# A change to a kernel

A Trainium2 kernel in Tile. Each change is traced through the code before it is run; then its result is given, and at the end why.

## The inputs

From the reference program:

~~~python
D_MODEL = 1024
BATCH = 1
SEQ = 512
DEPTH = 1
GROUP_HEADS = 4
HEAD_DIM = 64
GROUP_WIDTH = GROUP_HEADS * HEAD_DIM
N_GROUPS = 4
D_MIX = N_GROUPS * GROUP_WIDTH
IN_SIZES = (GROUP_WIDTH, GROUP_WIDTH, GROUP_WIDTH, GROUP_WIDTH, GROUP_HEADS, GROUP_HEADS, GROUP_WIDTH, GROUP_WIDTH, GROUP_WIDTH, GROUP_WIDTH, GROUP_WIDTH, GROUP_WIDTH, GROUP_WIDTH, GROUP_WIDTH, GROUP_WIDTH, GROUP_WIDTH)
N_IN = sum(IN_SIZES)
MLSTM_F_OFFSET = 4 * GROUP_WIDTH + GROUP_HEADS
MLSTM_CHUNK = 64
HGRN_CHUNK = 64
SCONV_WIDTH = 3
MOBA_BLOCK = 256
MOBA_TOPK = 3
MOBA_QCHUNK = 32
REL_BUCKETS = 32
REL_MAX_DIST = 128
N_MEM = 256
CROSS_HEADS = 4
CROSS_HEAD_DIM = 128
CROSS_WIDTH = CROSS_HEADS * CROSS_HEAD_DIM
D_FF = 2816
FFN_CONV_WIDTH = 3
RMS_EPS = 1e-6
NEG_BIG = -1e30
DEPTH_2 = 2
A_Q_HEADS = 8
A_KV_HEADS = 2
A_GROUP = A_Q_HEADS // A_KV_HEADS
A_WINDOW = 128
A_BLOCK = 128
B_HEADS = 8
GRID_W = 64
NA_KH = 8
NA_KW = 16
RET_HEADS = 8
RET_DK = D_MODEL // RET_HEADS
RET_CHUNK = 128
def setup_inputs(seed=0):
    out = dict(first_inputs(seed))
    for name, value in second_inputs(seed + 1).items():
        if name != "x":
            out[name + "_2"] = value
    return out
def setup_inputs(seed=0):
    import zlib
    import numpy as np
    out = dict(_drawn_inputs(seed))
    spreads = {}
    factors = {'mlstm_norm': 3.037,
     'hgrn_norm': 2.92,
     'ffn_conv_b': 8.0,
     'attn_norm_e_2': 8.0,
     'q_norm_a_2': 8.0,
     'k_norm_a_2': 8.0,
     'sink_a_2': 6.083,
     'q_norm_b_2': 8.0,
     'k_norm_b_2': 8.0,
     'rpb_b_2': 8.0,
     'ret_norm_o_2': 4.645,
     'ret_gn_o_2': 8.0,
     'mlp_norm_2': 3.254}
    for name, (base, spread) in spreads.items():
        noise = np.random.default_rng([zlib.crc32(name.encode()), seed]).standard_normal(out[name].shape)
        drawn = base * np.exp(spread * noise) if base else spread * noise
        out[name] = jnp.asarray(drawn.astype(out[name].dtype))
    for name, factor in factors.items():
        out[name] = (out[name] * factor).astype(out[name].dtype)
    return out
~~~

## The kernel

This version passes the check below. Parts that the changes do not touch are left out, as marked.

~~~python
import math
import numpy as np
import concourse.bass as bass
import concourse.tile as tile
from concourse import mybir
F32 = mybir.dt.float32
F32R = mybir.dt.float32r
I32 = mybir.dt.int32
AF = mybir.ActivationFunctionType
ALU = mybir.AluOpType
PSUM = bass.MemoryType.PSUM
T = 512
D = 1024
NK = D // 128
RMS_EPS = 1e-6
GN_EPS = 1e-5
# ... lines 17 to 22 left out
BAND_Q = [(0, 256), (0, 384), (128, 384), (256, 256)]
CAUSAL_K = [(0, 512), (128, 384), (256, 256), (384, 128)]
BAND_K = [(0, 256), (0, 384), (128, 384), (256, 256)]
def _offsets(blocks):
    off, n = [], 0
    for _, w in blocks:
        off.append(n)
        n += w
    return off
_IN = {n: 256 * i for i, n in enumerate(["m_q", "m_k", "m_v", "m_o"])}
_IN.update({"gates": 1024})
_IN.update({n: 1032 + 256 * i for i, n in enumerate(
# ... lines 35 to 41 stand in the diff
        ("norm_cross_post", 8), ("norm_ffn_pre", 8), ("norm_ffn_post", 8), ("attn_norm_e_2", 8),
        ("mlp_norm_0", 8), ("mlp_norm_1", 8), ("ret_norm_o_2", 8), ("b_in", 22),
        ("mlstm_norm", 2), ("hgrn_norm", 2), ("sconv_w", 6), ("ffn_conv_w", 3 * NFF),
        ("ffn_conv_b", NFF), ("q_norm_a_2", 1), ("k_norm_a_2", 1), ("q_norm_b_2", 1),
        ("k_norm_b_2", 1), ("sink_a_2", 8), ("ret_gn_o_2", 16), ("decay_fwd_o_2", 8),
# ... lines 47 to 56 left out
    for cols in groups:
# ... lines 58 to 68 left out
def layout(inp):
# ... lines 70 to 73 left out
    w_in, b_in = f["w_in"][0], f["b_in"][0]
    fm = [slice(_IN[g] + 128 * j, _IN[g] + 128 * (j + 1)) for g in FM_GROUPS for j in range(2)]
# ... lines 76 to 98 left out
    a["w_out_e"] = _pack_w(f["w_out_e_2"][0][rows], _tiles(0, 8))
# ... lines 100 to 165 left out
class Kernel:
    def __init__(self, tc, A, out, stop=None):
        self.tc, self.nc, self.A, self.out, self.stop = tc, tc.nc, A, out, stop
# ... lines 169 to 173 left out
    def tl(self, pool, shape, dt, tag, bufs):
        return pool.tile(shape, dt, name=self.nm(tag + "_"), tag=tag, bufs=bufs)
    def s(self):
        return self.tl(self.pa, [128, T], F32, "s", self.n_s)
    def m(self):
        return self.tl(self.pa, [128, T], F32, "m", 14)
    def ps(self, tag="acc", shape=(128, T)):
        return self.tl(self.pp, list(shape), F32, tag, {"acc": 3, "sc": 2, "pt": 2, "o": 1}[tag])
    def vec(self, name, j=0):
        c = Vecs.START[name] + j
        return self.vecs[:, c:c + 1]
    def f(self, r):
        return r.bitcast(F32)
    def mm3(self, ps, lhs, rhs, start, stop):
        (lh, ll), (rh, rl) = lhs, rhs
        mm = self.nc.tensor.matmul
        mm(ps, lhsT=lh, rhs=rh, start=start, stop=False, skip_group_check=True)
        mm(ps, lhsT=lh, rhs=rl, start=False, stop=False, skip_group_check=True)
        self.last_mm = mm(ps, lhsT=ll, rhs=rh, start=False, stop=stop, skip_group_check=True).ins
    def split(self, hi, lo, src, scale=None, bias=None):
# ... lines 194 to 203 left out
    def rsqrt(self, out, v, n, eps, tmp=None):
        nc = self.nc
        t = self.s()[:, :out.shape[-1]] if tmp is None else tmp
        t = t[:out.shape[0]]
        bias = {RMS_EPS: self.eps_col[:, 0:1], GN_EPS: self.eps_col[:, 1:2], 0.0: 0.0}[eps]
        nc.scalar.activation(out, v, AF.Ln, scale=1.0 / n, bias=bias)
        nc.scalar.activation(out, out, AF.Exp, scale=-0.5)
        nc.vector.scalar_tensor_tensor(t, out, -0.5 / n, out, op0=ALU.mult, op1=ALU.mult)
        nc.vector.scalar_tensor_tensor(t, v, n * eps, t, op0=ALU.add, op1=ALU.mult)
        nc.vector.scalar_tensor_tensor(out, t, 1.5, out, op0=ALU.add, op1=ALU.mult)
    def weight(self, name, g, cols, k0=0, kn=None):
# ... lines 215 to 218 left out
        wh, wl = [], []
# ... lines 220 to 231 left out
    def gemm(self, name, g, xs, n=T, order=None):
        xh, xl = xs
        wh, wl = self.weight(name, g, 128, 0, len(xh))
        ps = self.ps()
        order = order or list(range(len(xh)))
        for k in order:
            self.mm3(ps[:, :n], (wh[k], wl[k]), (xh[k][:, :n], xl[k][:, :n]), k == order[0], k == order[-1])
        return ps
    def gemm_group(self, name, gs, xs, tags):
        xh, xl = xs
        n, nb = len(xh), (len(gs) + 1) // 2
# ... lines 243 to 245 left out
        def mm(c, u, w, k):
            self.mm3(out(c, u), (w[0][k % 8], w[1][k % 8]), (xh[k][:, halves[c]], xl[k][:, halves[c]]),
                     k == 0 and u % 2 == 0, k == n - 1)
# ... lines 249 to 255 left out
        w = [self.weight(name, g, 128, last, n - last) for g in gs]
        yield
        for c in range(2):
            for k in range(last, n):
                for u in range(len(gs)):
                    mm(c, u, w[u], k)
            yield [(out(c, u), halves[c]) for u in range(len(gs))]
# ... lines 263 to 274 stand in the diff
        if first:
            nc.scalar.activation(acc[:, :n], src, AF.Square)
        else:
            q = self.s()
            nc.scalar.activation(q[:, :n], src, AF.Square)
            nc.vector.tensor_tensor(acc[:, :n], acc[:, :n], q[:, :n], op=ALU.add)
    def total(self, acc, n=T, mat=None):
        ps = self.ps("pt")
        self.nc.tensor.matmul(ps[:, :n], lhsT=self.ones if mat is None else mat, rhs=acc[:, :n], start=True, stop=True)
        return ps
    def rstd_of(self, X, n=T, r=None):
        acc = self.s()
        for k in range(len(X)):
            self.sq_acc(acc, X[k][:, :n], k == 0)
        if r is None:
            r = self.tl(self.pt, [128, T], F32, "rstd", 1)
        self.rsqrt(r[:, :n], self.total(acc, n)[:, :n], D, RMS_EPS)
        return r, acc
    def rstd_col(self, acc, ntok=4):
        ps = self.ps("pt")
        for j in range(ntok):
            self.nc.tensor.matmul(ps[:, j:j + 1], lhsT=acc[:, 128 * j:128 * j + 128], rhs=self.ones[:, :1],
                                  start=True, stop=True)
        r = self.tl(self.pt, [128, 4], F32, "rcol", 2)
        t = self.tl(self.pt, [128, 4], F32, "rcolt", 2)
        self.rsqrt(r[:, :ntok], ps[:, :ntok], D, RMS_EPS, tmp=t[:, :ntok])
        return r
    def xtile(self):
        return self.tl(self.px, [128, T], F32R, "x", 16)
    def gained(self, X, gain, n=T, mul=None):
        xh, xl = [], []
# ... lines 306 to 316 left out
    def softmax(self, q, k, V, e, qblk, kblk, bias, sink, y, evac):
# ... lines 318 to 320 left out
        P = self.tl(self.pa, [128, 1280], F32, "P", self.n_p)
        st = self.tl(self.pt, [128, 20], F32, "st", 6)
        mx, nm, sm, rs, es = (st[:, 4 * i:4 * i + 4] for i in range(5))
        for i, (c0, w) in enumerate(qblk):
            ps = self.ps("sc")
            qs = slice(128 * i, 128 * i + 128)
            self.mm3(ps[:, :w], (q[0][pr, qs], q[1][pr, qs]),
                     (k[0][pr, c0:c0 + w], k[1][pr, c0:c0 + w]), True, True)
            nc.vector.tensor_tensor_reduce(P[:, qo[i]:qo[i] + w], ps[:, :w], bias(i), 1.0,
                                           -3e38 if sink is None else sink, ALU.add, ALU.max, mx[:, i:i + 1])
        nc.vector.tensor_scalar(nm, mx, -1.0, None, op0=ALU.mult)
        if sink is not None:
            nc.scalar.activation(es, nm, AF.Exp, bias=sink)
# ... lines 334 to 346 stand in the diff
            pt = self.ps("pt")
            for c in range(0, w, 128):
                i = (t0 + c) // 128
                at = qo[i] + 128 * j - qblk[i][0]
# ... lines 351 to 356 stand in the diff
            sl = slice(ko[j], ko[j] + w)
            self.mm3(o[:64, t0:t0 + w], V(j), (Ph[:, sl], Pl[:, sl]), first, True)
            first = False
        evac(y[pr], o[:64])
        yield
    def values(self, nh, ones=False):
        t = []
        for i in range(2):
            n = nh * 96 if ones else nh * 64
            v = self.tl(self.pa, [128, 4, n], F32R, "v" + str(n), 2 if ones else 4)
            if ones:
                m = self.f(v).rearrange("p j (a c) -> p j a c", c=192)[:, :, :, 64:128]
                self.nc.gpsimd.memset(m, 1.0 - i)
            t.append(v)
        return t
# ... lines 372 to 382 left out
    def vat(V, h):
        return lambda j: tuple(v[:, j, 64 * h:64 * h + 64] for v in V)
    def run(self):
        tc, nc, A = self.tc, self.nc, self.A
        from contextlib import ExitStack
        with ExitStack() as ctx:
# ... lines 389 to 394 left out
            self.X = []
            for k in range(NK):
                x = self.pc.tile([128, T], F32, name=f"X{k}")
                self.X.append(x)
# ... lines 399 to 405 stand in the diff
            nc.vector.memset(self.ones, 1.0)
            self.eps_col = self.pc.tile([128, 2], F32, name="eps")
            nc.vector.memset(self.eps_col[:, 0:1], RMS_EPS)
            nc.vector.memset(self.eps_col[:, 1:2], GN_EPS)
            for i, step in enumerate((self.mixer, self.ffn, self.even,
# ... lines 411 to 416 left out
    def residual(self, m, ps, mul=None):
        nc = self.nc
        if mul is None:
            nc.vector.tensor_tensor(self.X[m], self.X[m], ps, op=ALU.add)
        else:
            t = self.s()
            nc.vector.tensor_tensor(t, ps, mul, op=ALU.mult)
            nc.vector.tensor_tensor(self.X[m], self.X[m], t, op=ALU.add)
    def out_post(self, name, ys, gain, nxt, first, hold, order=None):
        nc = self.nc
        acc, r = self.s(), self.s()
        acc2 = self.tl(self.pt, [128, T], F32, "acc2", 1)
        hg = [hold() for _ in range(NK)]
        r2 = self.tl(self.pt, [128, T], F32, "rstd", 1)
        halves = [slice(0, 256), slice(256, 512)]
        def evac(tiles):
            for m, ps, c in tiles:
                self.sq_acc(acc[:, c], ps, m == 0)
            for m, ps, c in tiles:
                nc.scalar.activation(hg[m][:, c], ps, AF.Identity, scale=self.vec(gain, m))
# ... lines 437 to 444 left out
        def squares(c, eng):
            for m in range(NK):
# ... lines 447 to 450 left out
                elif m > 1:
                    eng.tensor_tensor(acc2[:, c], acc2[:, c], q, op=ALU.add)
        A, B = halves
        split = list(range(NK - 3, NK))
        self.run_ahead([(lambda m=m: self.gemm(name, m, ys, order=order),
                         lambda ps, m=m: evac([(m, ps, slice(0, T))])) for m in range(NK - 3)])
        last = self.gemm_group(name, split, ys, ("acc", "acc", "acc", "o"))
        next(last)
# ... lines 459 to 465 stand in the diff
        evac([(m, *t) for m, t in zip(split, tail)])
        norm(B)
        got = [next(gen)]
        squares(A, nc.gpsimd)
        update(B)
        got.append(next(gen))
        done = self.last_mm
        squares(B, nc.vector)
        got = list(zip(*got)) + [[(self.gemm(first, 3, xs), slice(0, T))]]
        tot = []
# ... lines 476 to 489 left out
    def run_ahead(self, jobs):
        got = None
        for gemm, use in jobs:
            ps = gemm()
            if got:
                got()
            got = lambda use=use, ps=ps: use(ps)
        got()
    def mixer(self):
# ... lines 499 to 507 stand in the diff
                nc.scalar.dma_start(t, bass.AP(tensor=b.tensor, offset=b.offset + c, ap=[[0, 128], [1, n]]))
                return t
            def fm(group, j):
                ps = self.gemm("w_in_fm", FM_TILE[group, j], xs)
                return ps, self.vec("b_in", FM_TILE[group, j])
            def qk(group, j, scale=None):
                ps, bias = fm(group, j)
                h, l = (self.tl(pa, [128, T], F32R, "qk", 8) for _ in range(2))
                if scale is None:
                    self.split(h, l, ps, bias=bias)
                else:
                    t = self.s()
                    nc.vector.tensor_scalar(t, ps, bias, scale, op0=ALU.add, op1=ALU.mult)
# ... lines 521 to 552 stand in the diff
    def softplus(self, out, z):
        nc = self.nc
        nc.scalar.activation(out, z, AF.Abs)
        nc.scalar.activation(out, out, AF.Exp, scale=-1.0)
        nc.scalar.activation(out, out, AF.Ln, bias=1.0)
    def logsig(self, out, z):
# ... lines 559 to 565 stand in the diff
            t = self.s()
# ... lines 567 to 572 stand in the diff
            return z
        def silu(u):
            t = self.s()
            self.sigmoid(t, u)
            nc.vector.tensor_tensor(u, u, t, op=ALU.mult)
        ko = _offsets(CAUSAL_K)
        for a in range(2):
            z = proj("h_f", a)
            gk, g = self.m(), self.m()
# ... lines 582 to 585 left out
            nc.scalar.activation(k, gk, AF.Exp)
            nc.vector.tensor_tensor(gk, gk, g, op=ALU.subtract)
            ng = self.tl(self.pt, [128, 4], F32, "ng", 2)
            nc.vector.tensor_scalar(ng[:, :3], g[:, 127:384:128], -1.0, None, op0=ALU.mult)
            yield
            q = proj("h_q", a)
# ... lines 592 to 620 stand in the diff
                    pr = slice(64 * e, 64 * e + 64)
                    ps = self.ps("sc")
                    if L < 128:
# ... lines 624 to 630 stand in the diff
                            nc.vector.tensor_tensor(d3, p3, msk, op=ALU.mult)
                        else:
                            nc.vector.copy_predicated(d3, msk.bitcast(I32), p3)
                        continue
                    if L == 128:
                        AT.append((self.tl(pa, [128, 1280], F32R, "Ph", 2), self.tl(pa, [128, 1280], F32R, "Pl", 2)))
                        jobs = [(0, 128, 128), (2, 384, 128)]
                    else:
                        jobs = [(0, 256, 256), (1, 256, 256)]
# ... lines 640 to 657 stand in the diff
                    self.mm3(po[:64, t0:t0 + w], self.vat(V, 2 * a + e)(j), (AT[e][0][:, sl], AT[e][1][:, sl]),
                             j == 0, j == 3)
# ... lines 660 to 666 stand in the diff
    def mlstm(self, fm, qk, xs, brow):
        nc, pa = self.nc, self.pa
        V = self.values(4, ones=True)
        gates = self.tl(pa, [128, 4, 8], F32, "gates", 1)
        def evac(j, ps):
            t = self.s()
            nc.vector.tensor_tensor(t[:, :264], ps[:, :264], brow, op=ALU.add)
            nc.vector.tensor_copy(gates[:, j, :], t[:, 256:264])
            self.vsplit(V, j, t[:, :256])
# ... lines 676 to 678 left out
            ps = self.ps("pt")
# ... lines 680 to 691 left out
        nc.scalar.activation(em, em, AF.Exp, scale=2.0)
        nc.vector.tensor_scalar(nM, nM, -1.0, None, op0=ALU.mult)
        ps = self.ps("pt")
# ... lines 695 to 700 left out
        for a in range(2):
# ... lines 702 to 706 left out
            for e in range(2):
                h = 2 * a + e
                pr = slice(64 * e, 64 * e + 64)
                psM = self.ps("pt")
                nc.tensor.matmul(psM, lhsT=self.ident[:4, h:h + 1].to_broadcast([4, 128]), rhs=nM, start=True, stop=True)
                E = self.tl(pa, [128, 1280], F32, "P", self.n_p)
# ... lines 713 to 722 left out
                for j, (t0, w) in enumerate(CAUSAL_K):
                    ps = self.ps("sc")
# ... lines 725 to 728 left out
                    self.split(Wh[:, ko[j]:ko[j] + w], Wl[:, ko[j]:ko[j] + w], b)
                yield
                o = self.ps("o")
                for j, (t0, w) in enumerate(CAUSAL_K):
                    sl = slice(ko[j], ko[j] + w)
                    c = 192 * a + 64 * e
                    self.mm3(o[:, t0:], tuple(v[:, j, c:c + 128] for v in V), (Wh[:, sl], Wl[:, sl]), j == 0, j == 3)
# ... lines 736 to 741 stand in the diff
                c = 2 * a + 1 - e
                nc.vector.tensor_copy(pairsel[:, 64 * e:64 * e + 64], self.ident[:4, c:c + 1].to_broadcast([4, 64]))
            nc.tensor.matmul(psE, lhsT=pairsel, rhs=em, start=True, stop=True)
            nc.vector.scalar_tensor_tensor(dn, psE, 64 * RMS_EPS, dn, op0=ALU.mult, op1=ALU.max)
            acc, r = self.s(), self.s()
            nc.scalar.activation(acc, num, AF.Square)
# ... lines 748 to 753 stand in the diff
            pz, bias = fm("m_o", a)
            z, sg = self.s(), self.s()
            nc.scalar.activation(z, pz, AF.Identity, bias=bias)
            self.sigmoid(sg, z)
            nc.vector.scalar_tensor_tensor(self.X[a], num, self.vec("mlstm_norm", a), sg, op0=ALU.mult, op1=ALU.mult)
            yield
    def sconv(self, fm):
        nc = self.nc
        for a in range(2):
            z = []
            for g in ("c_c", "c_h", "c_b"):
                ps, bias = fm(g, a)
# ... lines 766 to 781 left out
    def moba(self, qk, xs, brow):
        nc, pa, A = self.nc, self.pa, self.A
        V = self.values(4)
        def evac(j, ps):
            t = self.s()
            nc.vector.tensor_tensor(t[:, :256], ps[:, :256], brow, op=ALU.add)
            self.vsplit(V, j, t[:, :256])
        self.gemm_tm("w_in_av", 0, 256, xs, evac)
        yield
        heads = []
        for a in range(2):
# ... lines 793 to 796 left out
            for e in range(2):
                b = self.m()
                nc.sync.dma_start(b, A["moba_bias"][2 * a + e])
                heads.append(self.softmax(q, k, self.vat(V, 2 * a + e), e, CAUSAL_Q, CAUSAL_K,
                                          lambda i, b=b: b[:, 384 - 128 * i:512], None, self.X[4 + a], nc.scalar.copy))
                next(heads[-1])
                yield
# ... lines 804 to 843 stand in the diff
        qs = []
        for h in range(4):
            q = [self.tl(pa, [128, T], F32R, "qk", 8) for _ in range(2)]
# ... lines 847 to 849 left out
            self.split(*q, t)
            qs.append(q)
        ys = [[], []]
        def head(h):
            qh, ql = qs[h]
            P = self.tl(pa, [128, 1280], F32, "P", self.n_p)[:, :1024].rearrange("p (i k) -> p i k", k=256)
            st = self.tl(self.pt, [128, 20], F32, "st", 6)
            mx, nm, sm, rs = (st[:, 4 * i:4 * i + 4] for i in range(4))
            for i2 in range(2):
                ps = self.ps("sc", (128, 2, 256))
                for u in range(2):
                    t = slice(128 * (2 * i2 + u), 128 * (2 * i2 + u) + 128)
                    self.mm3(ps[:, u, :], (qh[:, t], ql[:, t]), (K[0][:, h, :], K[1][:, h, :]), u == 0, True)
                i = slice(2 * i2, 2 * i2 + 2)
                nc.vector.tensor_reduce(mx[:, i], ps, mybir.AxisListType.X, ALU.max)
                nc.vector.tensor_scalar(nm[:, i], mx[:, i], -scale, None, op0=ALU.mult)
                for u in range(2):
# ... lines 867 to 877 stand in the diff
                for i in range(4):
# ... lines 879 to 885 stand in the diff
            ys[0].append(a)
# ... lines 887 to 894 stand in the diff
        nc = self.nc
        with self.tc.tile_pool(name="ffn", bufs=1) as pa:
            self.pa, self.n_s = pa, 13
            xs, r, first = self.nxt()
            ys, act = [[], []], {}
            def gemm(m):
                return first[m] if m < 4 else [(self.gemm("w_ffn_in", m, xs), slice(0, T))]
# ... lines 902 to 921 left out
            jobs = []
            for j in range(NFF):
                jobs.append((lambda j=j: gemm(2 * j), lambda p, j=j: gate(p, j)))
                jobs.append((lambda j=j: gemm(2 * j + 1), lambda p, j=j: up(p, j)))
            jobs[1:3] = jobs[2:0:-1]
            self.run_ahead(jobs)
            self.nxt = self.out_post("w_ffn_out", ys, "norm_ffn_post", "attn_norm_e_2",
                                     "w_e_a", self.s)
    def even(self):
        nc, A = self.nc, self.A
        with self.tc.tile_pool(name="even", bufs=1) as pa:
            self.pa, self.n_s = pa, 10
            xs, r, first = self.nxt()
            rel = pa.tile([128, 384], F32, name="rel")
            nc.scalar.dma_start(rel, A["c_rel"])
# ... lines 937 to 962 stand in the diff
                    if perm:
                        nc.vector.tensor_tensor(vt.rearrange("p (c r) -> p r c", r=8),
                                                ps.rearrange("p (r c) -> p r c", c=64),
# ... lines 966 to 1016 stand in the diff
            self.pa, self.n_s = pa, 12
            r, _ = self.rstd_of(self.X)
            xs = self.gained(self.X, f"mlp_norm_{layer}")
            r2 = pa.tile([128, T], F32, name="r2")
            nc.vector.tensor_tensor(r2, r, r, op=ALU.mult)
            for q in range(4):
                ys = [[], []]
# ... lines 1024 to 1035 left out
    def odd(self):
        nc, A = self.nc, self.A
        with self.tc.tile_pool(name="odd", bufs=1) as pa:
            self.pa, self.n_s = pa, 12
            r, acc = self.rstd_of(self.X)
            rc = self.rstd_col(acc)
            xs = self.gained(self.X, "ret_norm_o_2")
# ... lines 1043 to 1048 left out
            for half in range(2):
                yh, yl = [], []
# ... lines 1051 to 1063 left out
                    def evac(j, ps):
                        t = self.s()[:, :256]
                        st = self.tl(self.pt, [128, 20], F32, "st", 6)
                        nc.scalar.activation(t, ps[:, :256], AF.Copy, scale=rc[:, j:j + 1], accum_out=st[:, 0:1])
                        nc.vector.tensor_scalar(st[:, 1:2], st[:, 0:1], -1.0 / 256, None, op0=ALU.mult)
                        self.split(vh[:, j, :], vl[:, j, :], t, bias=st[:, 1:2])
# ... lines 1070 to 1084 left out
                        ps = self.ps("sc")
# ... lines 1086 to 1110 left out
def build(tc, A, out, stop=None):
# ... lines 1112 to 1116 left out
    arrays, A = {}, {}
    for name, a in layout(inputs).items():
        arrays[f"in_{name}_dram"] = a
        A[name] = nc.dram_tensor(f"in_{name}_dram", a.shape, mybir.dt.from_np(a.dtype), kind="ExternalInput").ap()
# ... lines 1121 to 1125 left out
~~~

## The check

Each version is built for the chip and then run in the instruction-level simulator with its race detector on. The run must end, and the outputs must be finite and agree with the reference within bounds. A version can fail by a data race, a semaphore race, a deadlock, NaN or inf, wrong values, a read of memory that it has not written, or a refusal by the build. The simulator fills memory that was never written with NaN and refuses most reads of bytes that still belong to an earlier tile. Tile gives a tile its slot at its first write; tiles of one tag take their slots in the order in which the code first writes them, while other ready work may be reordered; a deadlock over slots is found when the kernel is built.

## Change 1, to the kernel above

~~~diff
--- before.py
+++ after.py
@@ -35,7 +35,9 @@
     ["c_b", "c_c", "c_h", "a_q", "a_k", "a_v", "h_q", "h_f", "h_i", "h_g"])})
 FM_GROUPS = ["h_f", "h_q", "h_g", "m_q", "m_k", "m_o", "c_b", "c_c", "c_h", "a_q", "a_k"]
 FM_TILE = {(g, j): 2 * i + j for i, g in enumerate(FM_GROUPS) for j in range(2)}
-MIX_ORDER = "hhhm" "hmhhmhhahhahhah" "hchchh" "hchmhmhchmhmhchm" "mhhhch" "mmaaaaammaammaamma"
+MIX_ORDER = "hhhmhmhhmhhahhahhahhchhchhhchmhmmhchmhmmhchmhmmhhhhchhmmaaaammaamaaammaaammmmaakkkkkkkkk"
+CROSS_ORDER = "010201213233"
+EVEN_ORDER = "gggggfffAgBgAggffffCgBADgCBAgDCBgADffffCgBADgCBAgDCBgADffffCgBADCBADCBADfffCBADCBDCDoooo"
 class Vecs:
     LAYOUT = [
         ("norm_mix_pre", 8), ("norm_mix_post", 8), ("mem_norm", 8), ("norm_cross_pre", 8),
@@ -263,12 +265,24 @@
     def gemm_tm(self, name, g, cols, xs, evac, ntok=4):
         xh, xl = xs
         wh, wl = self.weight(name, g, cols)
-        tk = lambda ap, j: ap[:, 128 * j:128 * j + 128]
         for j in range(ntok):
             ps = self.ps()
             for k in range(len(xh)):
-                self.mm3(ps[:, :cols], (tk(xh[k], j), tk(xl[k], j)), (wh[k], wl[k]), k == 0, k == len(xh) - 1)
+                self.mm3(ps[:, :cols], self.token_tile(xs, k, j), (wh[k], wl[k]), k == 0, k == len(xh) - 1)
             evac(j, ps)
+    @staticmethod
+    def token_tile(xs, k, j):
+        return tuple(x[k][:, 128 * j:128 * j + 128] for x in xs)
+    def gemm_tm_as_ready(self, name, g, xs, evac):
+        wh, wl = self.weight(name, g, 256)
+        ps = [self.ps("sc") for _ in range(2)]
+        at = lambda j: ps[j // 2][:, 256 * (j % 2):256 * (j % 2) + 256]
+        n = len(xs[0])
+        for k in range(n):
+            for j in range(4):
+                self.mm3(at(j), self.token_tile(xs, k, j), (wh[k], wl[k]), k == 0 and j % 2 == 0, k == n - 1)
+        for j in range(4):
+            evac(j, at(j))
     def sq_acc(self, acc, src, first):
         nc = self.nc
         n = src.shape[-1]
@@ -334,13 +348,13 @@
         for i, (c0, w) in enumerate(qblk):
             b = P[:, qo[i]:qo[i] + w]
             nc.scalar.activation(b, b, AF.Exp, bias=nm[:, i:i + 1], accum_out=sm[:, i:i + 1])
+        yield
         if sink is not None:
             nc.vector.tensor_tensor(sm, sm, es, op=ALU.add)
         nc.vector.reciprocal(rs, sm)
         for i, (c0, w) in enumerate(qblk):
             b = P[:, qo[i]:qo[i] + w]
             nc.vector.tensor_scalar(b, b, rs[:, i:i + 1], None, op0=ALU.mult)
-        yield
         Ph = self.tl(self.pa, [128, 1280], F32R, "Ph", 2)
         Pl = self.tl(self.pa, [128, 1280], F32R, "Pl", 2)
         for j, (t0, w) in enumerate(kblk):
@@ -351,6 +365,7 @@
                 nc.tensor.transpose(pt[:, c:c + 128], P[:, at:at + 128], self.ident)
             sl = slice(ko[j], ko[j] + w)
             self.split(Ph[:, sl], Pl[:, sl], pt[:, :w])
+        yield
         o = self.ps("o")
         first = True
         for j, (t0, w) in sorted(enumerate(kblk), key=lambda z: -z[1][1]):
@@ -399,7 +414,7 @@
             self.vecs = self.pc.tile([128, Vecs.N], F32, name="vecs")
             nc.scalar.dma_start(self.vecs, A["vecs"])
             cm = self.pc.tile([128, A["c_mats"].shape[1]], F32, name="cm")
-            nc.scalar.dma_start(cm, A["c_mats"])
+            self.load_mats = lambda: nc.sync.dma_start(cm, A["c_mats"])
             m = [cm[:, 128 * i:128 * i + 128] for i in range(cm.shape[1] // 128)]
             self.ident, self.triu, self.levels, self.hsum, self.cross = m[0], m[1], m[2:9], m[9], m[10]
             self.ones = self.pc.tile([128, 128], F32, name="ones")
@@ -459,7 +474,7 @@
         evac([(m, *t) for m, t in zip(split, next(last))])
         norm(A)
         tail = next(last)
-        xs = [[self.xtile() for _ in range(NK)] for _ in range(2)]
+        xs = list(zip(*[[self.xtile() for _ in range(2)] for _ in range(NK)]))
         gen = self.gemm_group(first, (0, 1, 2), xs, ("sc", "sc", "acc", "acc"))
         next(gen)
         update(A)
@@ -499,9 +514,46 @@
         nc, A = self.nc, self.A
         with self.tc.tile_pool(name="mix", bufs=1) as pa:
             self.pa, self.n_s = pa, 6
-            for k in range(NK):
+            raw = ([self.tl(pa, [128, T], F32R, "qk", 8) for _ in range(NK)],
+                   [self.tl(pa, [128, T], F32R, "m", 14) for _ in range(NK)])
+            acc = self.s()
+            lead = [("h_f", 0), ("h_q", 0), ("h_g", 0)]
+            w = {}
+            ps = [self.ps() for _ in lead]
+            def enter(k):
                 nc.sync.dma_start(self.X[k], A["xT"][:, k, :])
-            r, _ = self.rstd_of(self.X)
+                self.split(raw[0][k], raw[1][k], self.X[k], scale=self.vec("norm_mix_pre", k))
+                self.sq_acc(acc, self.X[k], k == 0)
+            def half(i, h):
+                w[i, h] = self.weight("w_in_fm", FM_TILE[lead[i]], 128, 4 * h, 4)
+            def mm(k):
+                for i, p in enumerate(ps):
+                    wh, wl = w[i, k // 4]
+                    self.mm3(p, (wh[k % 4], wl[k % 4]), (raw[0][k], raw[1][k]), k == 0, k == NK - 1)
+            for i in range(3):
+                enter(i)
+                half(i, 0)
+            mm(0)
+            mm(1)
+            for i in range(3):
+                enter(3 + i)
+                half(i, 1)
+                mm(2 + i)
+            enter(6)
+            enter(7)
+            mm(5)
+            tot = self.total(acc)
+            mm(6)
+            mm(7)
+            self.load_mats()
+            r = self.tl(self.pt, [128, T], F32, "rstd", 1)
+            self.rsqrt(r, tot, D, RMS_EPS)
+            early = {}
+            for g, p in zip(lead, ps):
+                t = self.m()
+                nc.vector.tensor_tensor(t, p, r, op=ALU.mult)
+                nc.scalar.activation(t, t, AF.Identity, bias=self.vec("b_in", FM_TILE[g]))
+                early[g] = t
             xs = self.gained(self.X, "norm_mix_pre", mul=r)
             def brow(c, n):
                 b, t = A["b_rows"], self.m()[:, :n]
@@ -521,32 +573,28 @@
                     self.split(h, l, t)
                 return h, l
             self.n_p = 2
-            hg = self.hgrn(fm, xs, brow(0, 256))
+            hg = self.hgrn(fm, xs, brow(0, 256), early)
             ml = self.mlstm(fm, qk, xs, brow(256, 264))
             mo = self.moba(qk, xs, brow(520, 256))
             sc = self.sconv(fm)
-            run = {"h": hg, "m": ml, "a": mo, "c": sc}
+            ys = [[None] * NK, [None] * NK]
+            def results(ks, tag):
+                for k in ks:
+                    h, l = tag(), tag()
+                    self.split(h, l, self.X[k])
+                    ys[0][k], ys[1][k] = h, l
+            KV = []
+            run = {"h": hg, "m": ml, "a": mo, "c": sc, "k": self.memory(results, KV)}
             for c in MIX_ORDER:
                 next(run[c])
             for g in run.values():
                 assert next(g, None) is None
-            order = [6, 7, 2, 3, 0, 4, 1, 5]
-            ys = [[None] * NK, [None] * NK]
-            for i, k in enumerate(order):
-                if i < 4:
-                    h, l = (self.tl(pa, [128, T], F32R, "qk", 8) for _ in range(2))
-                else:
-                    if i % 2 == 0:
-                        w = [self.tl(pa, [128, 1280], F32R, t, 2) for t in ("Ph", "Pl")]
-                    h, l = (t[:, T * (i % 2):T * (i % 2) + T] for t in w)
-                self.split(h, l, self.X[k])
-                ys[0][k], ys[1][k] = h, l
+            results([0, 4, 1, 5], lambda: self.tl(pa, [128, T], F32R, "qk", 8))
             for k in range(NK):
                 nc.sync.dma_start(self.X[k], A["xT"][:, k, :])
-            K, V = self.memory()
             nxt = self.out_post("w_mix_out", ys, "norm_mix_post", "norm_cross_pre", "w_cq",
-                                self.m, order)
-            self.nxt = self.cross_attention(*nxt(), K, V)
+                                self.m, [6, 7, 2, 3, 0, 4, 1, 5])
+            self.nxt = self.cross_attention(*nxt(), *KV)
     def sigmoid(self, out, z, scale=None):
         self.logsig(out, z)
         self.nc.scalar.activation(out, out, AF.Exp)
@@ -559,7 +607,7 @@
         nc = self.nc
         self.softplus(out, z)
         nc.vector.scalar_tensor_tensor(out, z, 0.0, out, op0=ALU.min, op1=ALU.subtract)
-    def hgrn(self, fm, xs, brow):
+    def hgrn(self, fm, xs, brow, early):
         nc, pa = self.nc, self.pa
         V = self.values(4)
         def evac(j, ps):
@@ -567,6 +615,8 @@
             nc.vector.tensor_tensor(t[:, :256], ps[:, :256], brow, op=ALU.add)
             self.vsplit(V, j, t[:, :256])
         def proj(g, a):
+            if (g, a) in early:
+                return early[g, a]
             ps, bias = fm(g, a)
             z = self.m()
             nc.scalar.activation(z, ps, AF.Identity, bias=bias)
@@ -592,29 +642,38 @@
             silu(q)
             yield
             if a == 0:
-                self.gemm_tm("w_in_hi", 0, 256, xs, evac)
+                self.gemm_tm_as_ready("w_in_hi", 0, xs, evac)
                 yield
             dg = [self.m() for _ in range(2)]
             AT = []
-            for lv, L in enumerate((0, 1, 2, 4, 8, 16, 32, 64, 128, 256)):
+            def prepare(L):
                 if L == 0:
-                    kq = (k, q)
+                    return k, q
+                E = self.s()
+                gv, kv, qv, ev = (u.rearrange("p (n two l) -> p n two l", two=2, l=L) for u in (g, gk, q, E))
+                if L >= 128:
+                    for n in range(256 // L):
+                        c = (2 * n + 1) * L
+                        nc.scalar.activation(ev[:, n, 0, :], kv[:, n, 0, :], AF.Exp, bias=g[:, c - 1:c])
+                        nc.scalar.activation(ev[:, n, 1, :], gv[:, n, 1, :], AF.Exp,
+                                             bias=ng[:, c // 128 - 1:c // 128])
                 else:
-                    E = self.s()
-                    gv, kv, qv, ev = (u.rearrange("p (n two l) -> p n two l", two=2, l=L) for u in (g, gk, q, E))
-                    if L >= 128:
-                        for n in range(256 // L):
-                            c = (2 * n + 1) * L
-                            nc.scalar.activation(ev[:, n, 0, :], kv[:, n, 0, :], AF.Exp, bias=g[:, c - 1:c])
-                            nc.scalar.activation(ev[:, n, 1, :], gv[:, n, 1, :], AF.Exp,
-                                                 bias=ng[:, c // 128 - 1:c // 128])
-                    else:
-                        gr = gv[:, :, 0, L - 1:L].to_broadcast(list(gv[:, :, 0, :].shape))
-                        nc.vector.tensor_tensor(ev[:, :, 1, :], gv[:, :, 1, :], gr, op=ALU.subtract)
-                        nc.vector.tensor_tensor(ev[:, :, 0, :], kv[:, :, 0, :], gr, op=ALU.add)
-                        nc.scalar.activation(E, E, AF.Exp)
+                    gr = gv[:, :, 0, L - 1:L].to_broadcast(list(gv[:, :, 0, :].shape))
+                    nc.vector.tensor_tensor(ev[:, :, 1, :], gv[:, :, 1, :], gr, op=ALU.subtract)
+                    nc.vector.tensor_tensor(ev[:, :, 0, :], kv[:, :, 0, :], gr, op=ALU.add)
+                    nc.scalar.activation(E, E, AF.Exp)
+                return E, E
+            def right(L, E):
+                if L:
+                    qv, ev = (u.rearrange("p (n two l) -> p n two l", two=2, l=L) for u in (q, E))
                     nc.vector.tensor_tensor(ev[:, :, 1, :], ev[:, :, 1, :], qv[:, :, 1, :], op=ALU.mult)
-                    kq = (E, E)
+            lv = (0, 1, 2, 4, 8, 16, 32, 64, 128, 256)
+            nxt = prepare(0)
+            for i, L in enumerate(lv):
+                kq = nxt
+                if i + 1 < len(lv):
+                    nxt = prepare(lv[i + 1])
+                right(L, kq[0])
                 mm = lambda out, pr, ss, ts: nc.tensor.matmul(out, lhsT=kq[0][pr, ss], rhs=kq[1][pr, ts],
                                                               start=True, stop=True, skip_group_check=True)
                 for e in range(2):
@@ -624,7 +683,7 @@
                         for j in range(4):
                             sl = slice(128 * j, 128 * j + 128)
                             mm(ps[:, sl], pr, sl, sl)
-                        msk = (self.ident if L == 0 else self.levels[lv - 1])[:, None, :].to_broadcast([128, 4, 128])
+                        msk = (self.ident if L == 0 else self.levels[i - 1])[:, None, :].to_broadcast([128, 4, 128])
                         d3 = dg[e].rearrange("p (j t) -> p j t", t=128)
                         p3 = ps.rearrange("p (j t) -> p j t", t=128)
                         if L == 0:
@@ -640,18 +699,23 @@
                     at = 0
                     for j, t0, n in jobs:
                         mm(ps[:, at:at + n], pr, slice(128 * j, 128 * j + 128), slice(t0, t0 + n))
+                        at += n
+                    at = 0
+                    for j, t0, n in jobs:
                         c = ko[j] + t0 - 128 * j
                         self.split(AT[e][0][:, c:c + n], AT[e][1][:, c:c + n], ps[:, at:at + n])
                         at += n
                 yield
-            hg = proj("h_g", a)
-            silu(hg)
-            yield
-            o = self.m()
             for e in range(2):
                 for j in range(4):
                     sl = slice(ko[j], ko[j] + 128)
                     self.split(AT[e][0][:, sl], AT[e][1][:, sl], dg[e][:, 128 * j:128 * j + 128])
+            hg = proj("h_g", a)
+            yield
+            silu(hg)
+            yield
+            o = self.m()
+            for e in range(2):
                 po = self.ps("o")
                 for j, (t0, w) in enumerate(CAUSAL_K):
                     sl = slice(ko[j], ko[j] + w)
@@ -660,7 +724,9 @@
                 nc.scalar.copy(o[64 * e:64 * e + 64], po[:64])
             acc, r = self.s(), self.s()
             nc.scalar.activation(acc, o, AF.Square)
-            self.rsqrt(r, self.total(acc, mat=self.hsum), 64, RMS_EPS, tmp=acc)
+            tot = self.total(acc, mat=self.hsum)
+            yield
+            self.rsqrt(r, tot, 64, RMS_EPS, tmp=acc)
             nc.vector.tensor_tensor(o, o, r, op=ALU.mult)
             nc.vector.scalar_tensor_tensor(self.X[6 + a], o, self.vec("hgrn_norm", a), hg, op0=ALU.mult, op1=ALU.mult)
             yield
@@ -736,6 +802,7 @@
                 oth = slice(64 - 64 * e, 128 - 64 * e)
                 nc.scalar.copy(num[pr], o[pr])
                 nc.scalar.activation(dn[oth], o[oth], AF.Square, scale=math.sqrt(64 * RMS_EPS))
+                yield
             psE = self.ps("pt")
             pairsel = self.tl(self.pt, [128, 128], F32, "psel", 1)[:4, :]
             for e in range(2):
@@ -748,6 +815,7 @@
             ps = self.ps("pt")
             nc.tensor.matmul(ps, lhsT=self.hsum, rhs=acc, start=True, stop=False)
             nc.tensor.matmul(ps, lhsT=self.cross, rhs=dn, start=False, stop=True)
+            yield
             self.rsqrt(r, ps, 64, 0.0, tmp=acc)
             nc.vector.tensor_tensor(num, num, r, op=ALU.mult)
             yield
@@ -804,40 +872,45 @@
                 if len(heads) > 1:
                     next(heads[-2])
                     yield
-        next(heads[-1])
+                    next(heads[-2])
+                    yield
+        for _ in range(2):
+            next(heads[-1])
+            yield
+    def memory(self, results, out):
+        nc, A, pa = self.nc, self.A, self.pa
+        results([6, 7, 2, 3], self.xtile)
         yield
-    def memory(self):
-        nc, A, pa = self.nc, self.A, self.pa
         M = []
         for i in range(2):
-            t = self.tl(pa, [128, 4, 384], F32, "v384", 2)
-            nc.sync.dma_start(t[:, :, :256], A["memT"][:, 4 * i:4 * i + 4, :])
-            M += [t[:, k, :256] for k in range(4)]
+            t = self.tl(pa, [128, 1280], F32, "P", self.n_p)
+            t = t[:, :1024].rearrange("p (k n) -> p k n", n=256)
+            nc.sync.dma_start(t, A["memT"][:, 4 * i:4 * i + 4, :])
+            M += [t[:, k, :] for k in range(4)]
+        yield
         r, acc = self.rstd_of(M, 256, self.m())
-        rc = self.rstd_col(acc, 2)
-        room = []
-        for _ in range(2):
-            t = self.tl(pa, [128, 1280], F32R, "P", self.n_p)
-            room += [t[:, 256 * i:256 * i + 256] for i in range(5)]
-        for _ in range(3):
-            t = self.tl(pa, [128, T], F32R, "m", 14)
-            room += [t[:, 256 * i:256 * i + 256] for i in range(2)]
+        room = [t[:, c:c + 256] for t in [self.xtile() for _ in range(NK)] for c in (0, 256)]
         ms = [room[:NK], room[NK:]]
         for k in range(NK):
             self.split(ms[0][k], ms[1][k], M[k], scale=self.vec("mem_norm", k))
-        kh, kl, vh, vl = (self.tl(pa, [128, 4, 256], F32R, "v256", 4) for _ in range(4))
+        rc = self.rstd_col(acc, 2)
+        yield
+        kh, kl = (self.tl(pa, [128, 4, 256], F32R, "v256", 4) for _ in range(2))
         for h in range(4):
             ps = self.gemm("w_ck", h, ms, n=256)
             t = self.s()
             nc.vector.tensor_tensor(t[:, :256], ps[:, :256], r[:, :256], op=ALU.mult)
             self.split(kh[:, h, :], kl[:, h, :], t[:, :256])
-        vh, vl = (v.rearrange("p (j c) d -> p j (c d)", c=2) for v in (vh, vl))
+            yield
+        vh, vl = (self.tl(pa, [128, 4, 256], F32R, "v256", 4).rearrange("p (j c) d -> p j (c d)", c=2)
+                  for _ in range(2))
+        out += [(kh, kl), (vh, vl)]
         for c in range(2):
             def evac(j, ps, c=c):
                 self.split(vh[:, j, 256 * c:256 * c + 256], vl[:, j, 256 * c:256 * c + 256], ps[:, :256],
                            scale=rc[:, j:j + 1])
             self.gemm_tm("w_cv", c, 256, ms, evac, ntok=2)
-        return (kh, kl), (vh, vl)
+            yield
     def cross_attention(self, xs, rx, first, K, V):
         nc, pa = self.nc, self.pa
         scale = 128.0 ** -0.5
@@ -867,11 +940,10 @@
                     i = 2 * i2 + u
                     nc.scalar.activation(P[:, i, :], ps[:, u, :], AF.Exp, scale=scale, bias=nm[:, i:i + 1],
                                          accum_out=sm[:, i:i + 1])
+            yield
             nc.vector.reciprocal(rs, sm)
             for i in range(4):
                 nc.vector.tensor_scalar(P[:, i, :], P[:, i, :], rs[:, i:i + 1], None, op0=ALU.mult)
-            yield
-            o = self.ps("o")
             ph, pl = (self.tl(pa, [128, 1280], F32R, t, 2) for t in ("Ph", "Pl"))
             for j in range(2):
                 pt = self.ps("pt")
@@ -879,7 +951,10 @@
                     nc.tensor.transpose(pt[:, 128 * i:128 * i + 128], P[:, i, 128 * j:128 * j + 128], self.ident)
                 c = slice(T * j, T * j + T)
                 self.split(ph[:, c], pl[:, c], pt)
-                hs = slice(128 * h, 128 * h + 128)
+            yield
+            o = self.ps("o")
+            for j in range(2):
+                c, hs = slice(T * j, T * j + T), slice(128 * h, 128 * h + 128)
                 self.mm3(o, (V[0][:, j, hs], V[1][:, j, hs]), (ph[:, c], pl[:, c]), j == 0, j == 1)
             a, b = (self.tl(pa, [128, T], F32R, "m", 14) for _ in range(2))
             self.split(a, b, o)
@@ -887,8 +962,8 @@
             ys[1].append(b)
             yield
         run = [head(h) for h in range(4)]
-        for h in (0, 1, 0, 2, 1, 3, 2, 3):
-            next(run[h])
+        for h in CROSS_ORDER:
+            next(run[int(h)])
         return self.out_post("w_co", ys, "norm_cross_post", "norm_ffn_pre", "w_ffn_in",
                              lambda: self.tl(pa, [128, T], F32, "qk", 8))
     def ffn(self):
@@ -937,26 +1012,26 @@
             gq = pa.tile([128, 2], F32, name="gq")
             for i, n in enumerate(("q_norm_a_2", "q_norm_b_2")):
                 nc.vector.tensor_scalar(gq[:, i:i + 1], self.vec(n), 0.125, None, op0=ALU.mult)
-            ys = {}
+            ys = [self.tl(pa, [128, T], F32, "y", 8) for _ in range(8)]
             self.n_p = 3
             def gemm(name, m):
                 return first[m] if name == "w_e_a" and m < 4 else [(self.gemm(name, m, xs), slice(0, T))]
             def qk(name, m, gain, perm=False):
-                t, q, rs = self.s(), self.s(), self.s()
+                t, q = self.s(), self.s()
                 for ps, c in gemm(name, m):
                     nc.vector.tensor_tensor(t[:, c], ps, r[:, c], op=ALU.mult)
                 nc.scalar.activation(q, t, AF.Square)
+                yield
+                rs = self.s()
                 self.rsqrt(rs, self.total(q, mat=self.hsum), 64, RMS_EPS, tmp=q)
                 nc.vector.scalar_tensor_tensor(q, t, gain, rs, op0=ALU.mult, op1=ALU.mult)
-                h, l = (self.tl(pa, [128, T], F32R, "qk", 10) for _ in range(2))
+                h, l = (self.tl(pa, [128, T], F32R, "qk", 12) for _ in range(2))
                 if perm:
                     q = q.rearrange("p (r c) -> p c r", c=64)
                     self.split(h.rearrange("p (c r) -> p c r", r=8), l.rearrange("p (c r) -> p c r", r=8), q)
                 else:
                     self.split(h, l, q)
-                return h, l
-            def key(i):
-                return qk("w_e_a", 0, self.vec("k_norm_a_2"))
+                yield h, l
             def value(name, m, perm=False):
                 V, vt = self.values(2), self.s()
                 for ps, c in gemm(name, m):
@@ -966,51 +1041,78 @@
                                                 r.rearrange("p (r c) -> p r c", c=64), op=ALU.mult)
                     else:
                         nc.vector.tensor_tensor(vt[:, c], ps, r[:, c], op=ALU.mult)
+                yield
                 pv = self.ps("pt")
                 for j in range(4):
                     nc.tensor.transpose(pv[:, 128 * j:128 * j + 128], vt[:, 128 * j:128 * j + 128], self.ident)
                 self.split(V[0].rearrange("p j d -> p (j d)"), V[1].rearrange("p j d -> p (j d)"), pv)
-                return V
+                yield V
             def unperm(y, o):
                 nc.scalar.copy(y.rearrange("p (r c) -> p c r", c=64), o.rearrange("p (c r) -> p c r", r=8))
-            gemms, heads, env = [], [], {}
-            def head(kind, a, e):
-                if kind == "w":
+            jobs, env = [], {}
+            put = lambda key, gen, *args: jobs.append((key, gen(*args)))
+            put("k", qk, "w_e_a", 0, self.vec("k_norm_a_2"))
+            put("v", value, "w_e_a", 1)
+            put(("q", 0), qk, "w_e_a", 2, gq[:, 0:1])
+            put(("q", 1), qk, "w_e_a", 3, gq[:, 0:1])
+            for a in range(4):
+                put(("nq", a), qk, "w_e_b", 3 * a, gq[:, 1:2], True)
+                put(("nk", a), qk, "w_e_b", 3 * a + 1, self.vec("k_norm_b_2"), True)
+                put(("nv", a), value, "w_e_b", 3 * a + 2, True)
+                if a < 2:
+                    put(("q", a + 2), qk, "w_e_a", a + 4, gq[:, 0:1])
+            def begin():
+                for _, gen in jobs:
+                    next(gen)
+                    yield
+            def finish():
+                for key, gen in jobs:
+                    env[key] = next(gen)
+                    yield
+            def window(e):
+                for a in range(4):
                     b = self.tl(pa, [128, 384], F32, "gb", 2)
                     nc.vector.tensor_scalar(b, rel, -(2.0 ** -(a + 4 * e + 1)), None, op0=ALU.mult)
                     bias = lambda i: b[:, 128 * (i == 0):128 * (i == 0) + BAND_Q[i][1]]
-                    return self.softmax(env["q", a], env["k"], self.vat(env["v"], e), e, BAND_Q, BAND_K, bias,
-                                        self.vec("sink_a_2", a + 4 * e), ys[a], nc.scalar.copy)
-                b = self.tl(pa, [128, 896], F32, "nb", 2)
-                nc.sync.dma_start(b, A["na_bias"][2 * a + e])
-                bias = lambda i: b[:, (0, 256, 256, 640)[i]:(0, 256, 256, 640)[i] + BAND_Q[i][1]]
-                return self.softmax(env["nq", a], env["nk", a], self.vat(env["nv", a], e), e, BAND_Q, BAND_K, bias,
-                                    None, ys[4 + a], unperm)
-            def put(key, fn, *args):
-                gemms.append(lambda: env.__setitem__(key, fn(*args)))
-            for i in range(8):
-                ys[i] = self.tl(pa, [128, T], F32, "y", 8)
-            put("k", key, 0)
-            put("v", value, "w_e_a", 1)
-            for a in range(4):
-                put(("q", a), qk, "w_e_a", 2 + a, gq[:, 0:1])
-                put(("nq", a), qk, "w_e_b", 3 * a, gq[:, 1:2], True)
-                put(("nk", a), qk, "w_e_b", 3 * a + 1, self.vec("k_norm_b_2"), True)
-                put(("nv", a), value, "w_e_b", 3 * a + 2, True)
-                heads += [("w", a, 0), ("w", a, 1), ("n", a, 0), ("n", a, 1)]
-            run, done, lag = [], 0, 2
-            for i in range(len(heads) + lag):
-                while done < min(len(gemms), 5 + i):
-                    gemms[done]()
-                    done += 1
-                if i < len(heads):
-                    run.append(head(*heads[i]))
-                    next(run[i])
-                if i >= lag:
-                    next(run[i - lag])
-            y = self.gained([ys[i] for i in range(8)], None)
-            for m in range(NK):
-                self.residual(m, self.gemm("w_out_e", m, y, order=[0, 4, 1, 5, 2, 6, 3, 7]))
+                    yield from self.softmax(env["q", a], env["k"], self.vat(env["v"], e), e, BAND_Q, BAND_K, bias,
+                                            self.vec("sink_a_2", a + 4 * e), ys[a], nc.scalar.copy)
+            def neighbours(e):
+                for a in range(4):
+                    b = self.tl(pa, [128, 896], F32, "nb", 2)
+                    nc.sync.dma_start(b, A["na_bias"][2 * a + e])
+                    bias = lambda i: b[:, (0, 256, 256, 640)[i]:(0, 256, 256, 640)[i] + BAND_Q[i][1]]
+                    yield from self.softmax(env["nq", a], env["nk", a], self.vat(env["nv", a], e), e, BAND_Q, BAND_K,
+                                            bias, None, ys[4 + a], unperm)
+            yh, yl = [None] * NK, [None] * NK
+            begun = []
+            early = [0, 4, 1, 5, 2, 6]
+            def split_y(ks):
+                for k in ks:
+                    yh[k], yl[k] = self.xtile(), self.xtile()
+                    self.split(yh[k], yl[k], ys[k])
+            def out(m, w, ps, ks, start, stop):
+                for k in ks:
+                    self.mm3(ps, (w[0][k], w[1][k]), (yh[k], yl[k]), start and k == ks[0], stop and k == ks[-1])
+            def result():
+                split_y(early)
+                yield
+                for m in range(3):
+                    begun.append((self.weight("w_out_e", m, 128), self.ps()))
+                    out(m, *begun[m], early, True, False)
+                    yield
+            run = {"g": begin(), "f": finish(), "A": window(0), "B": window(1), "C": neighbours(0),
+                   "D": neighbours(1), "o": result()}
+            for c in EVEN_ORDER:
+                next(run[c])
+            for gen in run.values():
+                assert next(gen, None) is None
+            split_y([3, 7])
+            def rest(m):
+                if m < 3:
+                    out(m, *begun[m], [3, 7], False, True)
+                    return begun[m][1]
+                return self.gemm("w_out_e", m, (yh, yl))
+            self.run_ahead([(lambda m=m: rest(m), lambda ps, m=m: self.residual(m, ps)) for m in range(NK)])
     def mlp(self, layer):
         nc = self.nc
         with self.tc.tile_pool(name=f"mlp{layer}", bufs=1) as pa:
~~~

### Trace

1. Diff hunks in order.
 - `MIX_ORDER`, `CROSS_ORDER`, `EVEN_ORDER`: trip orders of generators.
 - `gemm_tm_as_ready`: two "sc" banks, four 256-column groups.
 - `softmax`: three yields; tags P, Ph, Pl, PSUM "pt", "o".
 - `load_mats`: `cm` arrives by a later DMA on sync.
 - `out_post`: `xs` built pairwise from tag "x" (16).
 - Mixer head: raw projections in "qk" (8), "m" (14), three "acc" banks; `early` tiles.
 - `results`, and `memory` as a generator: "x", "qk", "P", "v256".
 - `hgrn`: next level prepared ahead, extra yields; `mlstm` and `moba`: extra yields.
 - `cross_attention`: three segments a head.
 - `even`: `qk` and `value` become two-part generators; tags "s", "qk" 12, "y", "x"; three early "acc" banks.

2. `gemm_tm_as_ready`: does a second group in a bank lose its sum? At k=0, j=0 starts bank 0 and j=1 does not, with `k == 0 and j % 2 == 0`. The Trainium skill's PSUM page says a starting matmul clears the bits of the whole bank, and a later one without the flag overwrites where the bit is clear. So j=1 overwrites columns 256 to 511, then adds. The middle trips and k=7 add. Correct.

3. Mixer head. `mm(0)`, `mm(1)`, then i=0,1,2 give `mm(2)`, `mm(3)`, `mm(4)`, then 5, 6, 7. `mm(4)` needs `w[i, 1]` for all three i; `half(2, 1)` precedes it in trip i=2. X[4] entered at i=1. Each k runs once, start at 0, stop at 7. `early` is the raw sum times `r`, then the bias, which equals projecting the scaled input. `total` reads `self.ones`, not `cm`; `self.load_mats()` is called before any use of `ident`, `levels` or `hsum`. The slot count of `weight` (lines 215 to 231) is left out, so it is not judged.

4. `MIX_ORDER` counts. h: (3 + 10 + 4) + (2 + 10 + 4) = 33 yields, and the string holds 33. a: old 13, of which 4 are in left-out lines; new 1 + 4 + 4 + 6 + 2 = 17, and the string holds 17. m: old 17 plus three more for each a = 23; the string holds 23. c: 6 as before. k: 1 + 1 + 1 + 4 + 2 = 9, and 9 stand at the end.

5. Can Ph and Pl (2 each) run short in the mixer? `AT` takes both at h12 and is last read at h16; in the second half from h28 to h32. The string has no m between h12 and h16, and m12 comes before h28 with none until after h33. Taking the hidden m yields as all before the heads, W is made at m8 and m10 and read at m9 and m11, ahead of h28. PSUM "pt": on the same taking of the hidden yields, the tile held from m12 to m13 and `tot` held from h32 to h33 make two of two. The printed lines show no shortage there.

6. `memory`: `results([6, 7, 2, 3], self.xtile)` takes 8 of 16 "x" slots after every projection from `xs` has been written in the code, and `room` takes the other 8. `v256`: the hgrn and moba pairs are done, so K and V reuse their slots. X is reloaded only after the last `results`.

7. `cross_attention`: "010201213233" gives each head three trips. P: 0 and 1 live, 0 freed at its second trip, then 2 starts. Ph: at most heads 1 and 2 together. Fits two slots.

8. `even` counts: jobs are 4 + 12 + 2 = 18. The string holds g 18, f 18, A to D 12 each, o 4. Keys: A1 follows f3 (k, v, q0); C1 follows f7 (nv0); C4 follows f11; C7 follows f15; C10 follows f18. Every key is set before it is read.

9. `even` tag "s": how many tiles are open between `begin` and `finish`? `t, q = self.s(), self.s()` are both written in the first part of `qk`, and both are read after its yield: `self.total(q, mat=self.hsum)` and `scalar_tensor_tensor(q, t, gain, rs, ...)`. So two are held per `qk` job. `value` writes `vt` and transposes it after the yield, so one is held. The slots come from `self.pa, self.n_s = pa, 10`, a line outside every hunk: the shift is +75 both before the hunk at 887 ends and at 937, so nothing changed between.

10. Run "gggggfffAgBgAggffff". Jobs by index: 0 k, 1 v, 2 q0, 3 q1, 4 nq0, 5 nk0, 6 nv0, 7 q2, 8 nq1.
 - After ggggg: 2 + 1 + 2 + 2 + 2 = 9; `rs` of job 0 is the tenth. It fits.
 - After fff: jobs 3 and 4 open, 4 tiles.
 - Ag: job 5, 6 tiles. Bg: job 6, 7 tiles. A, then g: job 7, 9 tiles. g: job 8, `t` is the tenth and `q` the eleventh.
 Eleven tiles against ten slots.

11. Can one of the ten be released first by reordering? The oldest open tiles, t and q of job 3, are released only after job 3's `finish`. That part calls `rs = self.s()` and writes it in `self.rsqrt(rs, ...)`, and the final multiply needs `rs`. In the code's order, the first write of that `rs` comes after the first write of job 8's `q`, and tiles of one tag are first written in that order. Job 8's `q` waits for a slot; a slot needs job 3's `rs`; that `rs` stands behind job 8's `q`. The only `vt` open, job 6's, is read in f7, after f4 to f6 in the code. Its own transposes need no "s" tile, so could it go early? They need `pv`, a "pt" tile, whose first write follows the "pt" tiles of `total` for jobs 3 to 5. There are two "pt" slots, and job 3's `total` tile is held until `rsqrt` ends, which needs `rs`. Job 4's takes the other and is held likewise, so `pv` of job 6 cannot be written. The cycle stays closed.

12. Do the A and B trips in between free any "s" tile? `window` uses gb, P, st, sc, Ph, Pl, pt and o. Whether `split` takes a scratch from "s" is left out; it could only add to the count.

13. Remaining `even` places: `begun` holds three "acc" banks until `rest(0)` to `rest(2)`, and `run_ahead` evacuates the first before `rest(3)` asks for one. `xtile` takes 16 after the last `gemm` from `xs`. Both hold.

14. Weighing: one fault, the eleventh "s" tile of ten in `even`, does not depend on the schedule or on values, and it is met when the kernel is built, ahead of any simulation. The forecast is a deadlock over the slots of tag "s".

Verdict before the run: it deadlocks (chance of passing: 4 in 100).

### Result

The version deadlocked.

~~~text
DeadlockException: Deadlock detected!
Tile nb_1776_9067 (needed by I-9068, InstDMACopy from kernel.py::1082) is waiting for a slot of tag 'nb' of pool 'even' (bufs=2); all of that tag's slots are held by nb_1670_8565, nb_1693_8679.
Tile gb_1823_9294 (needed by I-9295, InstTensorScalarPtr from kernel.py::1075) is waiting for a slot of tag 'gb' of pool 'even' (bufs=2); all of that tag's slots are held by gb_1717_8792, gb_1740_8906.
Tile s_1649_8479 (needed by I-8518, InstActivation from kernel.py::1023) is waiting for a slot of tag 's' of pool 'even' (bufs=10); all of that tag's slots are held by s_1580_8187, s_1581_8188, s_1582_8191, s_1583_8192, s_1607_8295, s_1608_8296, s_1625_8368, s_1639_8437, s_1640_8438, s_1648_8478.
Tile pt_1666_8546 (needed by I-8547, InstMatmult from kernel.py::297) is waiting for a slot of tag 'pt' of pool 'ps' (bufs=2); all of that tag's slots are held by pt_1658_8520, pt_1662_8533.
Tile acc_1755_8950 (needed by I-8951, InstMatmult from kernel.py::192) is waiting for a slot of tag 'acc' of pool 'ps' (bufs=3); all of that tag's slots are held by acc_1685_8608, acc_1709_8723, acc_1732_8836.
Tile wh_1833_9328 (needed by I-9330, InstTensorCopy from kernel.py::228) is waiting for a slot of tag 'wh' of pool 'w' (bufs=6); all of that tag's slots are held by wh_1750_8940, wh_1753_8946, wh_1786_9100, wh_1789_9106, wh_1810_9215, wh_1813_9221.
Tile wf_1892_9601 (needed by I-9602, InstDMACopy from kernel.py::225) is waiting for a slot of tag 'wf' of pool 'w' (bufs=4); all of that tag's slots are held by wf_1832_9326, wf_1835_9332, wf_1855_9440, wf_1858_9446.
If the tiles on a line above must be live at the same time, raise bufs= for their tag or give some of them another tag.
  line 1224, in kernel: with tile.TileContext(nc) as tc:
~~~

## Trying a fix

Steps 10 and 11 found this. The message's `s_1649_8479` is job 8's `q`; the ten held tiles are `t` and `q` of jobs 3, 4, 5 and 7, job 6's `vt` (`s_1625_8368`) and job 8's `t`. Squaring after `qk`'s yield leaves one per open job.

~~~diff
--- before.py
+++ after.py
@@ -1018,10 +1018,10 @@
                 return first[m] if name == "w_e_a" and m < 4 else [(self.gemm(name, m, xs), slice(0, T))]
             def qk(name, m, gain, perm=False):
-                t, q = self.s(), self.s()
+                t = self.s()
                 for ps, c in gemm(name, m):
                     nc.vector.tensor_tensor(t[:, c], ps, r[:, c], op=ALU.mult)
+                yield
+                q, rs = self.s(), self.s()
                 nc.scalar.activation(q, t, AF.Square)
-                yield
-                rs = self.s()
                 self.rsqrt(rs, self.total(q, mat=self.hsum), 64, RMS_EPS, tmp=q)
                 nc.vector.scalar_tensor_tensor(q, t, gain, rs, op0=ALU.mult, op1=ALU.mult)
~~~

At most six jobs are open, so six "s" tiles wait across the yield; `q` and `rs` of the job being finished make eight of ten. The later runs of g and f also peak at six jobs. No space or PSUM tile is added, and the arithmetic is unchanged. Recounted live "qk" tiles peak at eight of twelve. A value or space fault behind the deadlock, or scratch hidden in `split`, is the remaining risk. Chance of passing: 87 in 100.

The patched version passed the check.

The run confirms that holding only `t` across the `yield` removes the deadlock; the patched version was not run on a chip. The patch cures the fault and keeps all three order strings and the two-part jobs. One step moves: `Square` no longer stands in the `begin` part, ahead of its job's `finish`. The pass does not prove the forecast's counts of eight "s" and eight "qk" tiles. The printed code shows no second place to mend.

## Why change 1 failed

The rule that decides is the check's own: tiles of one tag are first written in code order. Tiles held across a `yield` that fill their tag therefore deadlock when another tile of the tag waits for a slot and none of them can be freed without, directly or through another tag, a tile that is first written behind the waiting one. Before the change, `qk` and `value` ran whole in one call, so every tile that a job needed to free its own was first written ahead of the next job's.

On a chip. The build stops while the instructions are being ordered, so no program exists and nothing reaches a chip.

The trace in hindsight. Steps 9 to 11 decided it, and they hold: the count in step 10 and the closed cycle in step 11 are what the build reported. Step 5 rested on left-out yields of `mlstm` ("Taking the hidden m yields as all before the heads"). Step 12's open doubt about scratch in `split` does not matter to the fault: the ten holders fit `t`, `q` and `vt` alone. The code that the trace cleared in the mixer, `memory` and `cross_attention` stands unchanged in the patched version, which passed.

To carry over. When a helper is split at a yield, count the tiles of each tag held across it, at the most jobs the order string keeps open, plus those the oldest job needs to finish, against that tag's slots.
